# A change to a kernel

A Trainium2 kernel in Tile for eight cores. Each change is traced through the code before it is run; then its result is given, and at the end why.

## The inputs

From the reference program:

~~~python
D_MODEL = 1024
BATCH = 1
SEQ = 1024
DEPTH = 1
CHUNK = 64
WINDOW = 128
WIN_CHUNKS = WINDOW // CHUNK
KEY_BLOCK = WIN_CHUNKS * CHUNK
HEAD_DIM = 64
ATTN_WIDTH = D_MODEL // 2
N_Q_HEADS = ATTN_WIDTH // HEAD_DIM
N_KV_HEADS = 2
Q_PER_KV = N_Q_HEADS // N_KV_HEADS
KV_WIDTH = N_KV_HEADS * HEAD_DIM
POOL_WIDTH = D_MODEL - ATTN_WIDTH
POOL_WINDOWS = (2, 4, 8, 16)
N_POOL_GROUPS = len(POOL_WINDOWS)
POOL_GROUP_DIM = POOL_WIDTH // N_POOL_GROUPS
IN_WIDTH = ATTN_WIDTH + 2 * KV_WIDTH + POOL_WIDTH
MIX_WIDTH = ATTN_WIDTH + POOL_WIDTH
D_FF = -(-8 * D_MODEL // (3 * 256)) * 256
N_BUCKETS = 32
MAX_DISTANCE = 128
EPS = 1e-6
NEG_INF = -1e30
N_MOD = 6
kernel_name = "hybrid_swa_sink_pool_block"
_drawn_inputs = setup_float32
def setup_float32(seed: int = 0) -> dict:
    key = jax.random.key(0)
    ks = jax.random.split(key, 20)
    f32 = jnp.float32
    nrm = lambda k, shape, s: jax.random.normal(k, shape, f32) * s
    return {
        "x": nrm(ks[0], (BATCH, SEQ, D_MODEL), 1.0),
        "c": nrm(ks[1], (BATCH, D_MODEL), 1.0),
        "w_ada": nrm(ks[2], (DEPTH, D_MODEL, N_MOD * D_MODEL), 0.5 * D_MODEL ** -0.5),
        "b_ada": nrm(ks[3], (DEPTH, N_MOD * D_MODEL), 0.1),
        "norm1_gain": 1.0 + nrm(ks[4], (DEPTH, D_MODEL), 0.05),
        "w_in": nrm(ks[5], (DEPTH, D_MODEL, IN_WIDTH), D_MODEL ** -0.5),
        "q_gain": 1.0 + nrm(ks[6], (DEPTH, HEAD_DIM), 0.05),
        "k_gain": 1.0 + nrm(ks[7], (DEPTH, HEAD_DIM), 0.05),
        "attn_sinks": nrm(ks[8], (DEPTH, N_Q_HEADS), 0.5),
        "rel_bias_table": nrm(ks[9], (N_BUCKETS, N_Q_HEADS), 0.5),
        "w_pool": nrm(ks[10], (DEPTH, N_POOL_GROUPS, POOL_GROUP_DIM, POOL_GROUP_DIM), POOL_GROUP_DIM ** -0.5),
        "pool_scale": 1.0 + nrm(ks[11], (DEPTH, POOL_WIDTH), 0.1),
        "attn_out_gain": 1.0 + nrm(ks[12], (DEPTH, ATTN_WIDTH), 0.05),
        "pool_out_gain": 1.0 + nrm(ks[13], (DEPTH, POOL_WIDTH), 0.05),
        "w_out": nrm(ks[14], (DEPTH, MIX_WIDTH, D_MODEL), MIX_WIDTH ** -0.5),
        "norm2_gain": 1.0 + nrm(ks[15], (DEPTH, D_MODEL), 0.05),
        "w_gate": nrm(ks[16], (DEPTH, D_MODEL, D_FF), D_MODEL ** -0.5),
        "w_up": nrm(ks[17], (DEPTH, D_MODEL, D_FF), D_MODEL ** -0.5),
        "w_down": nrm(ks[18], (DEPTH, D_FF, D_MODEL), D_FF ** -0.5),
    }
def setup_float32(seed=0):
    import zlib
    import numpy as np
    out = dict(_drawn_inputs(seed))
    spreads = {}
    factors = {'norm1_gain': 4.099,
     'q_gain': 8.0,
     'k_gain': 8.0,
     'attn_sinks': 8.0,
     'attn_out_gain': 5.202,
     'pool_out_gain': 5.202,
     'norm2_gain': 4.005}
    for name, (base, spread) in spreads.items():
        noise = np.random.default_rng([zlib.crc32(name.encode()), seed]).standard_normal(out[name].shape)
        drawn = base * np.exp(spread * noise) if base else spread * noise
        out[name] = __import__('jax').numpy.asarray(drawn.astype(out[name].dtype))
    for name, factor in factors.items():
        out[name] = (out[name] * factor).astype(out[name].dtype)
    return out
def setup_inputs():
    return {k: jnp.asarray(v).astype(jnp.bfloat16) for k, v in setup_float32(0).items()}
~~~

## The kernel

This version passes the check below. Lines that stand in the diff are not repeated here, as marked.

~~~python
# ... lines 1 to 3 stand in the diff
    PhysicalAddress,
    get_dma_mask_from_physical,
    logical_to_physical_core_id,
)
BF = mybir.dt.bfloat16
F32 = mybir.dt.float32
FH = mybir.dt.float16
ALU = mybir.AluOpType
ACT = mybir.ActivationFunctionType
AX = mybir.AxisListType
EPS = 1e-6
NEG = -1e30
POOL_W = (2, 4, 8, 16)
REL_RUNS = [
    (15, 37), (14, 27), (13, 18), (12, 14), (11, 9), (10, 7), (9, 4), (8, 4),
    (7, 1), (6, 1), (5, 1), (4, 1), (3, 1), (2, 1), (1, 1), (0, 1),
# ... lines 20 to 25 stand in the diff
        "w_up": (None, None, "hbm"),
        "w_down": (None, "hbm", None),
    }
def peer(arm, rank):
    base = arm.logical % 128
    base -= base % 8
    phys = logical_to_physical_core_id(base + rank, arm.node_id_4, trn_type="TRN2")
    pa = PhysicalAddress.from_phys(phys)
# ... lines 34 to 66 stand in the diff
        tc.psum_pool(name="ps", bufs=8) as psp,
    ):
        def tl(shape, dt, name):
            return sb.tile(shape, dt, name=name)
# ... lines 71 to 81 stand in the diff
        ba1 = tl([1, 256], BF, "ba1")
# ... lines 83 to 99 stand in the diff
                out=wa1[:, 4 * q : 4 * q + 4, :],
# ... lines 101 to 136 stand in the diff
        for lo, hi in ((0, 384), (384, 896), (896, 1408)):
            nc.sync.dma_start(out=wg[:, :, lo:hi], in_=w_g[:, :, lo:hi])
            nc.sync.dma_start(out=wu[:, :, lo:hi], in_=w_u[:, :, lo:hi])
        ident = tl([128, 128], BF, "ident")
        G.memset(ident[:], 1.0)
        G.affine_select(
            out=ident[:], in_=ident[:], compare_op=ALU.is_equal, fill=0.0, base=0,
            pattern=[[-1, 128]], channel_multiplier=1,
# ... lines 145 to 167 stand in the diff
            V.reciprocal(ce[:], ce[:])
            cact = tl([8, 128], FH, "cact")
            V.tensor_tensor(cact[:], ce[:], crow[:], ALU.mult)
            pc = bank("pc", FH)
            T.transpose(pc[:, 0:8], cact[:], idh[0:8, 0:8])
            cT = tl([128, 8], FH, "cT")
            V.tensor_copy(cT[:], pc[:, 0:8])
            pm1 = bank("pm1")
            for k in range(8):
                T.matmul(pm1[0:1, 0:256], cT[:, k : k + 1], wa1[:, k, :], start=k == 0, stop=k == 7)
            mrow1 = tl([1, 256], FH, "mrow1")
            V.tensor_tensor(mrow1[:], pm1[0:1, 0:256], ba1[:], ALU.add)
            inc = cc.remote_dma_broadcast_einops(
                modr1[:], mrow1[:], remote_sem=s_m1, repeat="R p (a c) -> S (R p a) c", sizes={"a": 2}
# ... lines 182 to 269 stand in the diff
            qT = tl([128, 4, 128], FH, "qT")
            kT = tl([128, 192], FH, "kT")
            for u, n in ((0, 448), (1, 256)):
                sq = rot.tile([128, 512], BF, name="sq")
                S.activation(sq[:, 0:n], pqk[u][:, 0:n], ACT.Square)
                pss = bank("pss")
                T.matmul(pss[:, 0:n], blk[:], sq[:, 0:n], start=True, stop=True)
                rr = rot.tile([128, 512], F32, name="rr")
                rsqrt_mean(rr[:, 0:n], pss[:, 0:n], 64)
                if u == 0:
                    V.scalar_tensor_tensor(kT[:], pqk[0][:, 0:192], qkg[:], rr[:, 0:192], ALU.mult, ALU.mult)
# ... lines 281 to 287 stand in the diff
                pS.append(ps)
                gs = slice(64 * g, 64 * g + 64)
# ... lines 290 to 453 stand in the diff
                pd = bank("pd")
# ... lines 455 to 481 stand in the diff
                        n = 0
# ... lines 483 to 492 stand in the diff
                )
~~~

## The check

Each version is built for the chip and then run in the instruction-level simulator with its race detector on. The run must end, and the outputs must be finite and agree with the reference within bounds. A version can fail by a data race, a semaphore race, a deadlock, NaN or inf, wrong values, a read of memory that it has not written, or a refusal by the build. The simulator fills memory that was never written with NaN and refuses most reads of bytes that still belong to an earlier tile. Tile gives a tile its slot at its first write; tiles of one tag take their slots in the order in which the code first writes them, while other ready work may be reordered; a deadlock over slots is found when the kernel is built. The race detector takes semaphore waits and drains, with what follows from them, as order. Queue order serves between TensorE's matmuls and transposes, except in the row-tile case below; on another engine it does not order a compute instruction's write after an earlier compute instruction's read, whatever the distance. It also counts as data races, when nothing orders them, two engines on one PSUM bank and 32-partition quadrant, reads included; two matmuls from different row tiles of one tiling mode into one bank and quadrant; and two Pool instructions in which different Q7 cores both read or both write the same 16 partitions, the cores being counted from each operand's start partition. A wait on an engine's compute instruction covers its earlier compute instructions. Most reads of SBUF or PSUM bytes last written under another tensor's name are refused, padding included.

## Change 1, to the kernel above

~~~diff
--- before.py
+++ after.py
@@ -1,3 +1,4 @@
+import ml_dtypes
 import numpy as np
 from concourse import bass, mybir
 from concourse.libnrt import (
@@ -20,6 +21,7 @@
     (17, 1), (18, 1), (19, 1), (20, 1), (21, 1), (22, 1), (23, 1),
     (24, 4), (25, 4), (26, 7), (27, 9), (28, 14), (29, 18),
 ]
+NQ = 4
 def input_shard_spec():
     return {
         "w_gate": (None, None, "hbm"),
@@ -34,33 +36,42 @@
     mask = get_dma_mask_from_physical(arm.pa.phys, phys)
     return pa, mask
 def onehot_table():
-    t = np.zeros((32, 192), np.float32)
+    oh = np.zeros((32, 191), np.float32)
     r = 0
     for b, n in REL_RUNS:
-        t[b, r : r + n] = 1.0
+        oh[b, r : r + n] = 1.0
         r += n
     assert r == 191
-    return t
-def core_table():
-    t = np.ones((8, 66), np.float32)
-    for g, w in enumerate(POOL_W):
-        for s in range(16):
-            t[0, g * 16 + s] = w / min(s + 1, w)
-    t[:, 64] = 1.0
-    t[0, 64] = 0.0
-    t[:, 65] = 0.0
-    t[0, 65] = NEG
-    return t
+    t = np.zeros((128, 196), np.float32)
+    for i in range(4):
+        for j in range(3, 191):
+            t[32 * i : 32 * i + 32, j] = oh[:, 190 - j + i]
+        t[32 * i : 32 * i + 32, 192 + i] = 1.0
+    return t.astype(ml_dtypes.bfloat16)
+def band_table():
+    t = np.zeros((2, 144, 514), np.float32)
+    for first in range(2):
+        for g, w in enumerate(POOL_W):
+            for r in range(128):
+                cnt = min(r + 1, w) if first == 0 else w
+                for s in range(r - w + 1, r + 1):
+                    if s >= 0:
+                        t[first, s, 128 * g + r] = 1.0 / cnt
+                    elif first == 1:
+                        t[first, 144 + s, 128 * g + r] = 1.0 / cnt
+                t[first, r, 128 * g + r] -= 1.0
+    t[0, :, 512] = 1.0
+    return t.astype(np.float16)
 def kernel(tc, ins, outs):
     nc = tc.nc
     pid = nc.partition_id()
-    oh_d = nc.inline_tensor(onehot_table(), name="onehot_tab")
-    ct_d = nc.inline_tensor(core_table(), name="core_tab")
-    scratch = nc.dram_tensor("bias_scratch", [8, 64, 192], BF)
+    rt_d = nc.inline_tensor(onehot_table(), name="rel_tab")
+    bt_d = nc.inline_tensor(band_table(), name="band_tab")
     x = ins["x"][0]
     w_ada = ins["w_ada"][0].rearrange("(t p) n -> p t n", p=128)
     out = outs[0][0]
     V, S, G, T = nc.vector, nc.scalar, nc.gpsimd, nc.tensor
+    Pool = mybir.EngineType.Pool
     with (
         tc.sbuf_pool(name="sb", bufs=1) as sb,
         tc.sbuf_pool(name="rot", bufs=3) as rot,
@@ -71,11 +82,10 @@
         def bank(name, dt=F32):
             return psp.tile([128, 512 if dt == F32 else 1024], dt, tag="bank", name=name)
         modr1 = tl([16, 128], FH, "modr1")
-        row2 = tl([1, 4096], FH, "row2")
+        modr2 = tl([32, 128], FH, "modr2")
         h2T = tl([128, 2, 8, 128], BF, "h2T")
-        h2o = tl([128, 1024], BF, "h2o")
         precv = tl([128, 1024], BF, "precv")
-        gath = tl([128, 2, 7, 512], BF, "gath")
+        gath = tl([128, NQ, 7, 256], BF, "gath")
         crow = tl([8, 128], BF, "crow")
         wa1 = tl([128, 8, 256], BF, "wa1")
         wa2 = tl([128, 8, 512], BF, "wa2")
@@ -83,17 +93,22 @@
         ba2 = tl([1, 512], BF, "ba2")
         xm = tl([128, 1024], BF, "xm")
         xh = tl([64, 1024], BF, "xh")
-        vr = tl([30, 128], BF, "vr")
+        vn1 = tl([8, 128], BF, "vn1")
+        vqk = tl([2, 128], BF, "vqk")
+        vr = tl([16, 128], BF, "vr")
+        psb = tl([128, 512], BF, "psb")
         win = sb.tile([128, 8, 1280], BF, name="win", tag="wbig")
         wpool = tl([128, 4, 128], BF, "wpool")
         wout = tl([128, 8, 1024], BF, "wout")
         wg = tl([128, 8, 1408], BF, "wg")
         wu = tl([128, 8, 1408], BF, "wu")
-        tabl = tl([32, 8], BF, "tabl")
-        ohf = tl([32, 192], F32, "ohf")
-        ohb = tl([32, 192], BF, "ohb")
-        ctab = tl([128, 66], F32, "ctab")
+        tab4 = tl([128, 8], BF, "tab4")
+        rtab = tl([128, 196], BF, "rtab")
+        band = tl([128, 514], FH, "band")
+        bandh = tl([16, 514], FH, "bandh")
         sinkb = tl([128, 8], BF, "sinkb")
+        vec = lambda nm: ins[nm][0].rearrange("(k p) -> k p", p=128)
+        S.preload_act_table_set("natural_log_exp_and_others")
         nc.sync.dma_start(out=crow[:], in_=ins["c"][0].rearrange("(k p) -> k p", p=128))
         for q in range(2):
             nc.sync.dma_start(
@@ -101,36 +116,35 @@
                 in_=w_ada[:, 4 * q : 4 * q + 4, bass.ds(pid * 256, 256)],
             )
         nc.sync.dma_start(out=xm[:], in_=x[bass.ds(pid * 128, 128), :])
-        nc.scalar.dma_start(out=ba1[:], in_=ins["b_ada"][0:1, bass.ds(pid * 256, 256)])
         hoff = nc.snap((pid * 128 + 960) % 1024)
         nc.sync.dma_start(out=xh[:], in_=x[bass.ds(hoff, 64), :])
-        for i, (nm, n) in enumerate(
-            [("norm1_gain", 8), ("norm2_gain", 8), ("attn_out_gain", 4), ("pool_out_gain", 4), ("pool_scale", 4)]
-        ):
-            r0 = [0, 8, 16, 20, 24][i]
-            nc.scalar.dma_start(
-                out=vr[r0 : r0 + n, :], in_=ins[nm][0].rearrange("(k p) -> k p", p=128)
+        nc.scalar.dma_start(out=vn1[:], in_=vec("norm1_gain"))
+        nc.scalar.dma_start(out=ba1[:], in_=ins["b_ada"][0:1, bass.ds(pid * 256, 256)])
+        G.dma_start(out=rtab[:], in_=rt_d[:, :])
+        G.dma_start(out=tab4[:], in_=ins["rel_bias_table"][:, :].unsqueeze(0).to_broadcast([4, 32, 8]))
+        for i, nm in enumerate(("q_gain", "k_gain")):
+            G.dma_start(
+                out=vqk[i : i + 1, :].rearrange("o (a d) -> o a d", a=2),
+                in_=ins[nm][0:1, :].unsqueeze(1).to_broadcast([1, 2, 64]),
             )
-        for h in range(2):
-            nc.scalar.dma_start(out=vr[28:29, 64 * h : 64 * h + 64], in_=ins["q_gain"][0:1, :])
-            nc.scalar.dma_start(out=vr[29:30, 64 * h : 64 * h + 64], in_=ins["k_gain"][0:1, :])
-        nc.scalar.dma_start(out=ctab[:], in_=ct_d[bass.ds(pid, 1), :].to_broadcast([128, 66]))
-        nc.scalar.dma_start(out=ohf[:], in_=oh_d[:, :])
-        nc.scalar.dma_start(out=tabl[:], in_=ins["rel_bias_table"][:, :])
-        nc.scalar.dma_start(out=sinkb[:], in_=ins["attn_sinks"][0:1, :].to_broadcast([128, 8]))
         w_in = ins["w_in"][0].rearrange("(t p) n -> p t n", p=128)
         for q in range(4):
             nc.sync.dma_start(out=win[:, 2 * q : 2 * q + 2, :], in_=w_in[:, 2 * q : 2 * q + 2, :])
+        boff = nc.snap((pid + 7) // 8)
+        nc.sync.dma_start(out=sinkb[:], in_=ins["attn_sinks"][0:1, :].to_broadcast([128, 8]))
+        nc.sync.dma_start(out=band[:], in_=bt_d[bass.ds(boff, 1), 0:128, :].rearrange("o s n -> (o s) n"))
+        nc.sync.dma_start(out=bandh[:], in_=bt_d[bass.ds(boff, 1), 128:144, :].rearrange("o s n -> (o s) n"))
         nc.sync.dma_start(out=ba2[:], in_=ins["b_ada"][0:1, bass.ds(pid * 512 + 2048, 512)])
-        for q in range(2):
-            nc.sync.dma_start(
-                out=wa2[:, 4 * q : 4 * q + 4, :],
-                in_=w_ada[:, 4 * q : 4 * q + 4, bass.ds(pid * 512 + 2048, 512)],
-            )
+        nc.sync.dma_start(
+            out=wa2[:], in_=w_ada[:, :, bass.ds(pid * 512 + 2048, 512)],
+        )
         nc.sync.dma_start(out=wpool[:], in_=ins["w_pool"][0].rearrange("g c d -> c g d"))
+        nc.sync.dma_start(out=psb[:], in_=ins["pool_scale"][0:1, :].to_broadcast([128, 512]))
+        for r0, n, nm in ((0, 8, "norm2_gain"), (8, 4, "attn_out_gain"), (12, 4, "pool_out_gain")):
+            nc.sync.dma_start(out=vr[r0 : r0 + n, :], in_=vec(nm))
         w_out = ins["w_out"][0].rearrange("(t p) n -> p t n", p=128)
-        for q in range(4):
-            nc.sync.dma_start(out=wout[:, 2 * q : 2 * q + 2, :], in_=w_out[:, 2 * q : 2 * q + 2, :])
+        for q in (1, 0):
+            nc.sync.dma_start(out=wout[:, 4 * q : 4 * q + 4, :], in_=w_out[:, 4 * q : 4 * q + 4, :])
         w_g = ins["w_gate"][0].rearrange("(t p) n -> p t n", p=128)
         w_u = ins["w_up"][0].rearrange("(t p) n -> p t n", p=128)
         w_d = ins["w_down"][0].rearrange("(t p) n -> p t n", p=128)
@@ -145,23 +159,27 @@
         )
         idh = tl([128, 128], FH, "idh")
         V.tensor_copy(idh[:], ident[:])
+        idf = tl([128, 128], F32, "idf")
+        V.tensor_copy(idf[:], ident[:])
         ones = tl([128, 128], BF, "ones")
-        G.memset(ones[:], 1.0)
+        V.memset(ones[:], 1.0)
         blk = tl([128, 128], BF, "blk")
-        G.memset(blk[:], 0.0)
-        G.memset(blk[0:64, 0:64], 1.0)
-        G.memset(blk[64:128, 64:128], 1.0)
+        V.memset(blk[:], 0.0)
+        V.memset(blk[0:64, 0:64], 1.0)
+        V.memset(blk[64:128, 64:128], 1.0)
         epsb = tl([128, 1], F32, "epsb")
-        G.memset(epsb[:], EPS)
+        V.memset(epsb[:], EPS)
+        zrow = tl([1, 512], BF, "zrow")
+        V.memset(zrow[:], 0.0)
         def rsqrt_mean(dst, src, n):
             S.activation(dst, src, ACT.Ln, bias=epsb[0 : dst.shape[0], :], scale=1.0 / n)
             S.activation(dst, dst, ACT.Exp, scale=-0.5)
         with tc.collective(
             replica_groups=[list(range(8))],
-            shared_outs=[modr1[:], row2[:], h2T[:], precv[:], gath[:]],
-            sems=6,
+            shared_outs=[modr1[:], modr2[:], h2T[:], precv[:], gath[:]],
+            sems=4 + NQ,
         ) as cc:
-            s_m1, s_m2, s_h2, s_pr, s_g0, s_g1 = cc.sems
+            s_m1, s_m2, s_h2, s_pr, *s_g = cc.sems
             ce = tl([8, 128], F32, "ce")
             S.activation(ce[:], crow[:], ACT.Exp, scale=-1.0)
             V.tensor_scalar(ce[:], ce[:], 1.0, None, ALU.add)
@@ -182,88 +200,88 @@
             )
             cc.wait_inc(s_m1, inc, acquire=[modr1[:]])
             junk = tl([128, 1024], BF, "junk")
-            rs1 = tl([128, 2], F32, "rs1")
-            S.activation(junk[:], xm[:], ACT.Square, accum_out=rs1[:, 0:1])
-            S.activation(junk[0:64, :], xh[:], ACT.Square, accum_out=rs1[0:64, 1:2])
-            rsqrt_mean(rs1[:, 0:1], rs1[:, 0:1], 1024)
-            rsqrt_mean(rs1[0:64, 1:2], rs1[0:64, 1:2], 1024)
+            rs1 = tl([128, 1], F32, "rs1")
+            rs1h = tl([64, 1], F32, "rs1h")
+            S.activation(junk[:], xm[:], ACT.Square, accum_out=rs1[:])
+            rsqrt_mean(rs1[:], rs1[:], 1024)
+            S.activation(junk[0:64, :], xh[:], ACT.Square, accum_out=rs1h[:])
+            rsqrt_mean(rs1h[:], rs1h[:], 1024)
             xn = tl([128, 1024], FH, "xn")
             xnh = tl([64, 1024], FH, "xnh")
-            V.tensor_scalar(xn[:], xm[:], rs1[:, 0:1], None, ALU.mult)
-            V.tensor_scalar(xnh[:], xh[:], rs1[0:64, 1:2], None, ALU.mult)
+            V.tensor_scalar(xn[:], xm[:], rs1[:], None, ALU.mult)
+            V.tensor_scalar(xnh[:], xh[:], rs1h[:], None, ALU.mult)
             pxt = [bank("pxt0", FH), bank("pxt1", FH)]
             for k in range(8):
-                dst = pxt[k // 4][:, 192 * (k % 4) : 192 * (k % 4) + 192]
+                dst = pxt[k % 2][:, 192 * (k // 2) : 192 * (k // 2) + 192]
+                T.transpose(dst[:, 64:192], xn[:, 128 * k : 128 * k + 128], idh[:])
                 T.transpose(dst[:, 0:64], xnh[:, 128 * k : 128 * k + 128], idh[0:64, 0:64])
-                T.transpose(dst[:, 64:192], xn[:, 128 * k : 128 * k + 128], idh[:])
+            pxr = bank("pxr", BF)
+            for k in range(8):
+                T.transpose(pxr[:, 128 * k : 128 * k + 128], xm[:, 128 * k : 128 * k + 128], ident[:])
+            xT = tl([128, 8, 128], BF, "xT")
+            S.copy(xT[:].rearrange("p k r -> p (k r)"), pxr[:])
             pv = bank("pv", BF)
-            T.transpose(pv[:, 0:30], vr[:], ident[0:30, 0:30])
-            vc = tl([128, 30], F32, "vc")
-            V.tensor_copy(vc[:], pv[:, 0:30])
+            T.transpose(pv[:, 0:8], vn1[:], ident[0:8, 0:8])
+            T.transpose(pv[:, 8:10], vqk[:], ident[0:2, 0:2])
+            vc = tl([128, 10], F32, "vc")
+            V.tensor_copy(vc[:], pv[:, 0:10])
             qkg = tl([128, 1], F32, "qkg")
-            V.scalar_tensor_tensor(qkg[:], vc[:, 28:29], 0.125, vc[:, 29:30], ALU.mult, ALU.mult)
-            pgs = tl([128, 4], F32, "pgs")
-            V.tensor_tensor(pgs[:], vc[:, 20:24], vc[:, 24:28], ALU.mult)
+            V.scalar_tensor_tensor(qkg[:], vc[:, 8:9], 0.125, vc[:, 9:10], ALU.mult, ALU.mult)
+            bd = tl([128, 4, 8], BF, "bd")
+            V.tensor_tensor(
+                bd[:], tab4[:].unsqueeze(1).to_broadcast([128, 4, 8]),
+                rtab[:, 192:196].unsqueeze(2).to_broadcast([128, 4, 8]), ALU.mult,
+            )
+            biasM = tl([64, 8, 128], BF, "biasM")
+            biasF = tl([64, 8, 128], BF, "biasF")
+            for b in range(2):
+                pb = bank("pb")
+                for kb in range(16):
+                    kk = 16 * b + kb
+                    T.matmul(
+                        pb[0:64, 32 * kb : 32 * kb + 32], rtab[:, 127 - 4 * kk : 191 - 4 * kk],
+                        bd[:].rearrange("p i h -> p (i h)"), start=True, stop=True,
+                    )
+                V.tensor_copy(
+                    biasM[:, :, 64 * b : 64 * b + 64], pb[0:64, :].rearrange("q (k h) -> q h k", h=8)
+                )
             pmt = bank("pmt", FH)
             T.transpose(pmt[:, 0:16], modr1[:], idh[0:16, 0:16])
             a1 = tl([128, 8], F32, "a1")
             b1 = tl([128, 8], F32, "b1")
             V.scalar_tensor_tensor(a1[:], pmt[:, 8:16], 1.0, vc[:, 0:8], ALU.add, ALU.mult)
             V.tensor_copy(b1[:], pmt[:, 0:8])
-            hT = tl([128, 8, 192], FH, "hT")
-            for k in range(8):
-                src = pxt[k // 4][:, 192 * (k % 4) : 192 * (k % 4) + 192]
+            hT = [tl([128, 4, 192], FH, "hT0"), tl([128, 4, 192], FH, "hT1")]
+            for k in range(8):
+                src = pxt[k % 2][:, 192 * (k // 2) : 192 * (k // 2) + 192]
                 if k % 2 == 0:
-                    V.tensor_scalar(hT[:, k, :], src, a1[:, k : k + 1], b1[:, k : k + 1], ALU.mult, ALU.add)
+                    V.tensor_scalar(hT[0][:, k // 2, :], src, a1[:, k : k + 1], b1[:, k : k + 1], ALU.mult, ALU.add)
                 else:
-                    S.activation(hT[:, k, :], src, ACT.Identity, bias=b1[:, k : k + 1], scale=a1[:, k : k + 1])
-            V.tensor_copy(ohb[:], ohf[:])
-            pb = bank("pb")
-            T.matmul(pb[0:8, 0:192], tabl[:], ohb[:], start=True, stop=True)
-            bv = tl([8, 192], BF, "bv")
-            V.tensor_copy(bv[:], pb[0:8, 0:192])
-            nc.scalar.dma_start(
-                out=scratch[:, :, :], in_=bv[:].unsqueeze(1).to_broadcast([8, 64, 192])
-            )
-            biasM = tl([128, 4, 128], BF, "biasM")
-            biasF = tl([128, 4, 128], BF, "biasF")
-            sc_ap = scratch[:, :, :]
-            for g in range(2):
-                nc.scalar.dma_start(
-                    out=biasM[64 * g : 64 * g + 64, :, :],
-                    in_=bass.AP(sc_ap.tensor, g * 4 * 64 * 192 + 63, [[191, 64], [64 * 192, 4], [1, 128]]),
-                )
-            V.tensor_copy(biasF[:, :, 64:128], biasM[:, :, 64:128])
-            V.tensor_scalar(biasF[:, :, 0:64], biasM[:, :, 0:64], ctab[:, 65:66], None, ALU.add)
-            nsink = tl([128, 8], F32, "nsink")
-            V.tensor_scalar(nsink[:], sinkb[:], -1.0, None, ALU.mult)
+                    S.activation(hT[1][:, k // 2, :], src, ACT.Identity, bias=b1[:, k : k + 1], scale=a1[:, k : k + 1])
+            def h_(k, lo, hi):
+                return hT[k % 2][:, k // 2, lo:hi]
             wq = tl([128, 8, 4, 2, 64], BF, "wq")
             for k in range(8):
                 V.tensor_copy(wq[:, k], win[:, k, 0:512].rearrange("p (g j d) -> p j g d", g=2, j=4))
             pqk = [bank("pqk0"), bank("pqk1")]
             for k in range(8):
-                T.matmul(pqk[0][:, 0:192], win[:, k, 512:640], hT[:, k, :], start=k == 0, stop=k == 7)
+                T.matmul(pqk[0][:, 0:192], win[:, k, 512:640], h_(k, 0, 192), start=k == 0, stop=k == 7)
             for j in range(4):
                 o = pqk[j // 2][:, (192 if j < 2 else 0) + 128 * (j % 2) :][:, 0:128]
                 for k in range(8):
-                    T.matmul(o, wq[:, k, j].rearrange("p g d -> p (g d)"), hT[:, k, 64:192], start=k == 0, stop=k == 7)
+                    T.matmul(o, wq[:, k, j].rearrange("p g d -> p (g d)"), h_(k, 64, 192), start=k == 0, stop=k == 7)
             pvv = bank("pvv")
             for c in range(2):
                 for k in range(8):
                     T.matmul(
-                        pvv[:, 128 * c : 128 * c + 128], hT[:, k, 64 * c : 64 * c + 128], win[:, k, 640:768],
+                        pvv[:, 128 * c : 128 * c + 128], h_(k, 64 * c, 64 * c + 128), win[:, k, 640:768],
                         start=k == 0, stop=k == 7,
                     )
-            vt = tl([128, 2, 128], BF, "vt")
-            S.copy(vt[:], pvv[:, 0:256])
-            ppt = [bank("ppt0"), bank("ppt1")]
-            for g in range(4):
-                o = ppt[g // 2][:, 144 * (g % 2) : 144 * (g % 2) + 144]
-                for k in range(8):
-                    T.matmul(
-                        o, win[:, k, 768 + 128 * g : 896 + 128 * g], hT[:, k, 48:192],
-                        start=k == 0, stop=k == 7,
-                    )
+            ppo, pph = bank("ppo"), bank("pph")
+            for k in range(8):
+                T.matmul(ppo[:], h_(k, 64, 192), win[:, k, 768:1280], start=k == 0, stop=k == 7)
+            for k in range(8):
+                T.matmul(pph[0:16, :], h_(k, 48, 64), win[:, k, 768:1280], start=k == 0, stop=k == 7)
             wd = sb.tile([128, 11, 1024], BF, name="wd", tag="wbig")
             for lo, hi in ((0, 4), (4, 8), (8, 11)):
                 nc.sync.dma_start(out=wd[:, lo:hi, :], in_=w_d[:, lo:hi, :])
@@ -281,7 +299,14 @@
                     V.tensor_tensor(qT[:, 0:2, :], pqk[0][:, 192:448], rr[:, 192:448], ALU.mult)
                 else:
                     V.tensor_tensor(qT[:, 2:4, :], pqk[1][:, 0:256], rr[:, 0:256], ALU.mult)
-            PT = tl([128, 2, 4, 128], BF, "PT")
+            negf = tl([128, 1], F32, "negf")
+            V.tensor_scalar(negf[:], band[:, 512:513], NEG, None, ALU.mult)
+            V.tensor_copy(biasF[:, :, 64:128], biasM[:, :, 64:128])
+            V.tensor_scalar(biasF[:, :, 0:64], biasM[:, :, 0:64], negf[0:64, :], None, ALU.add)
+            nsink = tl([128, 8], F32, "nsink")
+            V.tensor_scalar(nsink[:], sinkb[:], -1.0, None, ALU.mult)
+            vt = tl([128, 2, 128], BF, "vt")
+            V.tensor_copy(vt[:].rearrange("p c d -> p (c d)"), pvv[:, 0:256])
             pS = []
             for g in range(2):
                 ps = bank("pS%d" % g)
@@ -290,164 +315,230 @@
                 for c in range(2):
                     bt = biasF if c == 0 else biasM
                     cs = slice(64 * c, 64 * c + 64)
-                    T.matmul(ps[cs, :], ident[gs, gs], bt[gs, :, :], start=True, stop=False)
+                    T.matmul(
+                        ps[cs, :], ident[0:64, 0:64], bt[:, 4 * g : 4 * g + 4, :].rearrange("q h k -> q (h k)"),
+                        start=True, stop=False,
+                    )
                     for j in range(4):
                         T.matmul(
                             ps[cs, 128 * j : 128 * j + 128], qT[gs, j, cs], kT[gs, 64 * c : 64 * c + 128],
                             start=False, stop=j == 3,
                         )
+            prow = tl([128, 512], FH, "prow")
+            prowh = tl([16, 512], FH, "prowh")
+            S.copy(prow[:], ppo[:])
+            S.copy(prowh[:], pph[0:16, :])
+            pmx = bank("pmx")
+            for g in range(4):
+                gc = slice(128 * g, 128 * g + 128)
+                T.matmul(pmx[:, gc], prow[:, gc], band[:, gc], start=True, stop=False)
+                T.matmul(pmx[:, gc], prowh[:, gc], bandh[:, gc], start=False, stop=True)
+            mixT = tl([128, 512], FH, "mixT")
+            S.copy(mixT[:], pmx[:])
+            py = bank("py")
+            for g in range(4):
+                gc = slice(128 * g, 128 * g + 128)
+                T.matmul(py[:, gc], mixT[:, gc], wpool[:, g, :], start=True, stop=True)
+            P = tl([128, 2, 4, 128], FH, "P")
+            PT = tl([128, 2, 4, 128], FH, "PT")
+            an = tl([128, 8, 64], FH, "an")
+            nm = tl([128, 8], F32, "nm")
+            den = tl([128, 8], F32, "den")
+            es = tl([128, 8], F32, "es")
+            mx = tl([128, 8], F32, "mx")
+            pat = [None, None]
             for g in range(2):
-                ps = pS[g]
-                mx = rot.tile([128, 4], F32, name="mx")
-                V.tensor_reduce(mx[:], ps[:].rearrange("p (j k) -> p j k", j=4), AX.X, ALU.max)
-                nm = rot.tile([128, 4], F32, name="nm")
-                V.scalar_tensor_tensor(nm[:], mx[:], -1.0, nsink[:, 4 * g : 4 * g + 4], ALU.mult, ALU.min)
-                den = rot.tile([128, 4], F32, name="den")
-                P = rot.tile([128, 4, 128], BF, name="P")
+                g4 = slice(4 * g, 4 * g + 4)
+                ps3 = pS[g][:].rearrange("p (j k) -> p j k", j=4)
+                V.tensor_reduce(mx[:, g4], ps3, AX.X, ALU.max)
+                V.scalar_tensor_tensor(nm[:, g4], mx[:, g4], -1.0, nsink[:, g4], ALU.mult, ALU.min)
+                if g == 0:
+                    for j in range(4):
+                        S.activation(
+                            P[:, g, j, :], ps3[:, j, :], ACT.Exp, bias=nm[:, j : j + 1],
+                            accum_out=den[:, j : j + 1],
+                        )
+                else:
+                    s1 = tl([128, 4, 128], F32, "s1")
+                    V.tensor_tensor(s1[:], ps3, nm[:, g4].unsqueeze(2).to_broadcast([128, 4, 128]), ALU.add)
+                    S.activation(P[:, g], s1[:], ACT.Exp)
+            V.tensor_tensor(es[:], nm[:], nsink[:], ALU.subtract)
+            S.activation(es[:], es[:], ACT.Exp)
+            for g in range(2):
+                pt = bank("pt", FH)
                 for j in range(4):
-                    S.activation(
-                        P[:, j, :], ps[:, 128 * j : 128 * j + 128], ACT.Exp, bias=nm[:, j : j + 1],
-                        accum_out=den[:, j : j + 1],
-                    )
-                es = rot.tile([128, 4], F32, name="es")
-                V.tensor_tensor(es[:], nm[:], nsink[:, 4 * g : 4 * g + 4], ALU.subtract)
-                S.activation(es[:], es[:], ACT.Exp)
-                V.tensor_tensor(den[:], den[:], es[:], ALU.add)
-                V.reciprocal(den[:], den[:])
-                pt = bank("pt", BF)
-                for j in range(4):
-                    V.tensor_scalar(P[:, j, :], P[:, j, :], den[:, j : j + 1], None, ALU.mult)
-                    T.transpose(pt[:, 128 * j : 128 * j + 128], P[:, j, :], ident[:])
+                    T.transpose(pt[:, 128 * j : 128 * j + 128], P[:, g, j, :], idh[:])
+                ptf = PT[:, g].rearrange("p j r -> p (j r)")
                 if g == 0:
-                    S.copy(PT[:, g], pt[:, 0:512])
+                    V.tensor_copy(ptf, pt[:, 0:512])
                 else:
-                    V.tensor_copy(PT[:, g], pt[:, 0:512])
-            pat = bank("pat")
-            patv = pat[:].rearrange("p (m r) -> p m r", m=4)
-            for g in range(2):
-                for par in range(2):
-                    for c in range(2):
+                    S.copy(ptf, pt[:, 0:512])
+                pat[g] = bank("pat%d" % g)
+                for c in range(2):
+                    for j in range(4):
                         T.matmul(
-                            patv[64 * par : 64 * par + 64, 2 * g : 2 * g + 2, 64 * c : 64 * c + 64],
-                            vt[:, c, 64 * g : 64 * g + 64],
-                            PT[:, g, par::2, 64 * c : 64 * c + 64],
+                            pat[g][64 * c : 64 * c + 64, 64 * j : 64 * j + 64],
+                            PT[:, g, j, 64 * c : 64 * c + 64], vt[:, c, 64 * g : 64 * g + 64],
                             start=True, stop=True,
                         )
-            pT = tl([128, 4, 144], F32, "pT")
-            for h in range(2):
-                pv3 = ppt[h][:, 0:288].rearrange("p (g t) -> p g t", g=2)
-                V.tensor_scalar(pT[:, 2 * h : 2 * h + 2, 0:16], pv3[:, :, 0:16], ctab[:, 64:65], None, ALU.mult)
-                S.copy(pT[:, 2 * h : 2 * h + 2, 16:144], pv3[:, :, 16:144])
-            sA = tl([128, 4, 144], F32, "sA")
-            sB = tl([128, 3, 144], F32, "sB")
-            sC = tl([128, 2, 144], F32, "sC")
-            sD = tl([128, 1, 144], F32, "sD")
-            G.tensor_tensor(sA[:, :, 1:144], pT[:, :, 1:144], pT[:, :, 0:143], ALU.add)
-            G.tensor_tensor(sB[:, :, 3:144], sA[:, 1:4, 3:144], sA[:, 1:4, 1:142], ALU.add)
-            G.tensor_tensor(sC[:, :, 7:144], sB[:, 1:3, 7:144], sB[:, 1:3, 3:140], ALU.add)
-            G.tensor_tensor(sD[:, :, 15:144], sC[:, 1:2, 15:144], sC[:, 1:2, 7:136], ALU.add)
-            mixT = tl([128, 4, 128], BF, "mixT")
-            for g, sx in enumerate((sA, sB, sC, sD)):
-                G.tensor_tensor(sx[:, 0, 16:32], sx[:, 0, 16:32], ctab[:, 16 * g : 16 * g + 16], ALU.mult)
-                V.scalar_tensor_tensor(
-                    mixT[:, g, :], sx[:, 0, 16:144], 1.0 / POOL_W[g], pT[:, g, 16:144], ALU.mult, ALU.subtract
-                )
-            py = bank("py")
-            for g in range(4):
-                T.matmul(py[:, 128 * g : 128 * g + 128], wpool[:, g, :], mixT[:, g, :], start=True, stop=True)
-            mg = tl([128, 8, 128], BF, "mg")
-            def branch_norm(src, m0, gains, scales):
-                sq = rot.tile([128, 512], BF, name="sq")
-                if scales is None:
-                    S.activation(sq[:], src, ACT.Square)
-                else:
-                    for i in range(4):
-                        S.activation(
-                            sq[:, 128 * i : 128 * i + 128], src[:, 128 * i : 128 * i + 128], ACT.Square,
-                            scale=scales[:, i : i + 1],
-                        )
-                pss = bank("pss")
-                for i in range(4):
-                    T.matmul(pss[:, 0:128], ones[:], sq[:, 128 * i : 128 * i + 128], start=i == 0, stop=i == 3)
-                rr = rot.tile([128, 512], F32, name="rr")
-                rsqrt_mean(rr[:, 0:128], pss[:, 0:128], 512)
-                for i in range(4):
-                    V.scalar_tensor_tensor(
-                        mg[:, m0 + i, :], src[:, 128 * i : 128 * i + 128], gains[:, i : i + 1], rr[:, 0:128],
-                        ALU.mult, ALU.mult,
-                    )
-            branch_norm(py[:], 4, pgs, vc[:, 24:28])
-            branch_norm(pat[:], 0, vc[:, 16:20], None)
+            V.tensor_reduce(den[:, 4:8], P[:, 1], AX.X, ALU.add)
+            rden = tl([128, 8], F32, "rden")
+            ssa = tl([128, 2], F32, "ssa")
+            for g in range(2):
+                g4 = slice(4 * g, 4 * g + 4)
+                V.tensor_tensor(rden[:, g4], den[:, g4], es[:, g4], ALU.add)
+                V.reciprocal(rden[:, g4], rden[:, g4])
+                V.tensor_tensor(
+                    an[:, g4, :], pat[g][:, 0:256].rearrange("p (j d) -> p j d", j=4),
+                    rden[:, g4].unsqueeze(2).to_broadcast([128, 4, 64]), ALU.mult,
+                )
+                S.activation(
+                    junk[:, 256 * g : 256 * g + 256], an[:, g4, :].rearrange("p j d -> p (j d)"), ACT.Square,
+                    accum_out=ssa[:, g : g + 1],
+                )
             pm2 = bank("pm2")
             for k in range(8):
                 T.matmul(pm2[0:1, :], cT[:, k : k + 1], wa2[:, k, :], start=k == 0, stop=k == 7)
             mrow2 = tl([1, 512], FH, "mrow2")
             V.tensor_tensor(mrow2[:], pm2[0:1, :], ba2[:], ALU.add)
             inc = cc.remote_dma_broadcast_einops(
-                row2[:], mrow2[:], remote_sem=s_m2, repeat="R p c -> S p (R c)"
+                modr2[:], mrow2[:], remote_sem=s_m2, repeat="R p (a c) -> S (R p a) c", sizes={"a": 4}
             )
-            cc.wait_inc(s_m2, inc, acquire=[row2[:]])
-            gb = [tl([128, 1024], BF, "gb1"), tl([128, 1024], BF, "gb2")]
-            for i, off in enumerate((0, 3072)):
-                for h in range(2):
-                    pg = bank("pg")
-                    T.matmul(pg[:], ones[0:1, :], row2[:, off + 512 * h : off + 512 * h + 512], start=True, stop=True)
-                    S.copy(gb[i][:, 512 * h : 512 * h + 512], pg[:])
-            pmc = bank("pmc")
-            for i in range(16):
-                T.matmul(pmc[:, i : i + 1], row2[:, 1024 + 128 * i : 1152 + 128 * i], ones[0:1, 0:1], start=True, stop=True)
+            cc.wait_inc(s_m2, inc, acquire=[modr2[:]])
+            mg = [tl([128, 2, 128], BF, "mg%d" % i) for i in range(4)]
+            vc2 = tl([128, 16], F32, "vc2")
+            pv2 = bank("pv2", BF)
+            T.transpose(pv2[:, 0:16], vr[:], ident[0:16, 0:16])
+            V.tensor_copy(vc2[:], pv2[:, 0:16])
+            def branch_turn(src, rr, m0, gcol, name):
+                dg = tl([128, 128], FH, "dg" + name)
+                V.tensor_scalar(dg[:], idh[:], rr, None, ALU.mult)
+                for half in range(2):
+                    ptr = bank("ptr")
+                    for i in range(2):
+                        t = 2 * half + i
+                        T.matmul(
+                            ptr[:, 128 * i : 128 * i + 128], src[:, 128 * t : 128 * t + 128], dg[:],
+                            start=True, stop=True,
+                        )
+                    dst = mg[(m0 + 2 * half) // 2]
+                    for i in range(2):
+                        gain = vc2[:, gcol + 2 * half + i : gcol + 2 * half + i + 1]
+                        sl = ptr[:, 128 * i : 128 * i + 128]
+                        if half == 0:
+                            V.tensor_scalar(dst[:, i, :], sl, gain, None, ALU.mult)
+                        else:
+                            S.activation(dst[:, i, :], sl, ACT.Copy, scale=gain)
+            pn = tl([128, 512], FH, "pn")
+            V.tensor_tensor(pn[:], py[:], psb[:], ALU.mult)
+            rp = tl([128, 1], F32, "rp")
+            S.activation(junk[:, 512:1024], pn[:], ACT.Square, accum_out=rp[:])
+            rsqrt_mean(rp[:], rp[:], 512)
+            branch_turn(pn, rp[:], 4, 12, "p")
+            ra = tl([128, 1], F32, "ra")
+            V.tensor_tensor(ra[:], ssa[:, 0:1], ssa[:, 1:2], ALU.add)
+            rsqrt_mean(ra[:], ra[:], 512)
+            branch_turn(an[:].rearrange("p h d -> p (h d)"), ra[:], 0, 8, "a")
+            pmt2 = bank("pmt2", FH)
+            T.transpose(pmt2[:, 0:32], modr2[:], idh[0:32, 0:32])
+            mc2 = tl([128, 32], F32, "mc2")
+            V.tensor_copy(mc2[:], pmt2[:, 0:32])
             a2 = tl([128, 8], F32, "a2")
-            b2 = tl([128, 8], F32, "b2")
-            V.scalar_tensor_tensor(a2[:], pmc[:, 8:16], 1.0, vc[:, 8:16], ALU.add, ALU.mult)
-            V.tensor_copy(b2[:], pmc[:, 0:8])
-            for m in (4, 5, 6, 7, 0, 1, 2, 3):
-                G.tensor_tensor(wout[:, m, :], wout[:, m, :], gb[0][:], ALU.mult)
-            for m in range(11):
-                G.tensor_tensor(wd[:, m, :], wd[:, m, :], gb[1][:], ALU.mult)
+            V.scalar_tensor_tensor(a2[:], mc2[:, 16:24], 1.0, vc2[:, 0:8], ALU.add, ALU.mult)
             px = [bank("px0"), bank("px1")]
-            ss2 = tl([128, 2], F32, "ss2")
-            for h in range(2):
-                hs = slice(512 * h, 512 * h + 512)
-                T.matmul(px[h][:], ident[:], xm[:, hs], start=True, stop=False)
-                for i, m in enumerate((4, 5, 6, 7, 0, 1, 2, 3)):
-                    T.matmul(px[h][:], mg[:, m, :], wout[:, m, hs], start=False, stop=i == 7)
-                S.activation(junk[:, hs], px[h][:], ACT.Square, accum_out=ss2[:, h : h + 1])
-            r2 = tl([128, 1], F32, "r2")
-            V.tensor_tensor(r2[:], ss2[:, 0:1], ss2[:, 1:2], ALU.add)
-            rsqrt_mean(r2[:], r2[:], 1024)
-            S.activation(h2o[:, 0:512], px[0][:], ACT.Copy, scale=r2[:])
-            V.tensor_scalar(h2o[:, 512:1024], px[1][:], r2[:], None, ALU.mult)
-            ph = bank("ph", BF)
-            for k in range(8):
-                T.transpose(ph[:, 128 * k : 128 * k + 128], h2o[:, 128 * k : 128 * k + 128], ident[:])
-            for k in range(8):
-                src = ph[:, 128 * k : 128 * k + 128]
-                if k % 2 == 0:
-                    V.tensor_scalar(h2T[:, 0, k, :], src, a2[:, k : k + 1], b2[:, k : k + 1], ALU.mult, ALU.add)
+            for b in range(2):
+                T.matmul(px[b][:], ones[0:1, :], zrow[:], start=True, stop=False)
+            for ms in ((4, 5, 6, 7), (0, 1, 2, 3)):
+                for t in range(8):
+                    for m in ms:
+                        T.matmul(
+                            px[t // 4][:, 128 * (t % 4) : 128 * (t % 4) + 128],
+                            wout[:, m, 128 * t : 128 * t + 128], mg[m // 2][:, m % 2, :],
+                            start=False, stop=m == 3 and t % 4 == 3,
+                        )
+            x1T = tl([128, 8, 128], F32, "x1T")
+            sq2 = tl([128, 8, 128], BF, "sq2")
+            pn2 = bank("pn2")
+            for t in range(8):
+                V.scalar_tensor_tensor(
+                    x1T[:, t, :], px[t // 4][:, 128 * (t % 4) : 128 * (t % 4) + 128], mc2[:, t : t + 1],
+                    xT[:, t, :], ALU.mult, ALU.add,
+                )
+                if t % 2 == 1:
+                    S.activation(sq2[:, t - 1 : t + 1, :], x1T[:, t - 1 : t + 1, :], ACT.Square)
+                    for u in (t - 1, t):
+                        T.matmul(pn2[:, 0:128], ones[:], sq2[:, u, :], start=u == 0, stop=u == 7)
+            r2 = tl([128, 128], F32, "r2")
+            rsqrt_mean(r2[:], pn2[:, 0:128], 1024)
+            tn = [tl([128, 4, 128], FH, "tn%d" % i) for i in range(2)]
+            for i in range(2):
+                V.tensor_tensor(
+                    tn[i][:], x1T[:, 4 * i : 4 * i + 4, :], r2[:].unsqueeze(1).to_broadcast([128, 4, 128]), ALU.mult
+                )
+            for k in range(8):
+                if k < 4:
+                    S.activation(
+                        h2T[:, 0, k, :], tn[0][:, k, :], ACT.Identity, bias=mc2[:, 8 + k : 9 + k],
+                        scale=a2[:, k : k + 1],
+                    )
                 else:
-                    S.activation(h2T[:, 0, k, :], src, ACT.Identity, bias=b2[:, k : k + 1], scale=a2[:, k : k + 1])
-            x1 = tl([128, 1024], F32, "x1")
-            for h in range(2):
-                V.tensor_copy(x1[:, 512 * h : 512 * h + 512], px[h][:])
-            for arm in tc.SwitchCoreId([mybir.EngineType.Pool], n=512):
+                    V.tensor_scalar(
+                        h2T[:, 0, k, :], tn[1][:, k - 4, :], a2[:, k : k + 1], mc2[:, 8 + k : 9 + k],
+                        ALU.mult, ALU.add,
+                    )
+            for arm in tc.SwitchCoreId([Pool], n=512):
                 pa, mask = peer(arm, (arm.logical % 8) ^ 1)
                 cc.remote_dma(
                     h2T[:, 1], h2T[:, 0], remote_sem=s_h2, pid=pa.pnc, routing_id=pa.rid, dma_engine_mask=mask
                 )
                 cc.wait_inc(s_h2, mask.bit_count(), acquire=[h2T[:, 1]])
+            x1 = tl([128, 1024], F32, "x1")
+            for b in range(2):
+                px1 = bank("px1")
+                for t in range(4):
+                    T.transpose(px1[:, 128 * t : 128 * t + 128], x1T[:, 4 * b + t, :], idf[:])
+                V.tensor_copy(x1[:, 512 * b : 512 * b + 512], px1[:])
             actT = tl([128, 11, 256], BF, "actT")
-            for f in range(11):
-                pf = bank("pf")
+            pfs = {}
+            def gate_up(f, rows):
+                pf = pfs.setdefault(f, None) or bank("pf")
+                pfs[f] = pf
                 fs = slice(128 * f, 128 * f + 128)
                 for i, w in enumerate((wg, wu)):
                     for k in range(8):
-                        T.matmul(
-                            pf[:, 256 * i : 256 * i + 256], w[:, k, fs], h2T[:, :, k, :],
-                            start=k == 0, stop=k == 7,
-                        )
+                        if rows is None:
+                            o, r = pf[:, 256 * i : 256 * i + 256], h2T[:, :, k, :]
+                        else:
+                            o, r = pf[:, 256 * i + 128 * rows :][:, 0:128], h2T[:, rows, k, :]
+                        T.matmul(o, w[:, k, fs], r, start=k == 0, stop=k == 7)
+            def act(f):
+                pf = pfs[f]
                 sg = rot.tile([128, 256], F32, name="sg")
                 S.activation(sg[:], pf[:, 0:256], ACT.Silu)
                 V.tensor_tensor(actT[:, f, :], pf[:, 256:512], sg[:], ALU.mult)
+            gate_up(0, 0)
+            gate_up(1, 0)
+            gate_up(0, 1)
+            gate_up(1, 1)
+            act(0)
+            act(1)
+            for f in range(2, 11):
+                gate_up(f, None)
+                act(f)
+            dg2 = tl([128, 8, 128], FH, "dg2")
+            G.tensor_tensor(
+                dg2[:], idh[:].unsqueeze(1).to_broadcast([128, 8, 128]),
+                mc2[:, 24:32].unsqueeze(2).to_broadcast([128, 8, 128]), ALU.mult,
+            )
+            gb2 = tl([128, 1024], BF, "gb2")
+            for b in range(2):
+                pg = bank("pg")
+                T.matmul(
+                    pg[:], ones[:], dg2[:, 4 * b : 4 * b + 4, :].rearrange("p m c -> p (m c)"), start=True, stop=True
+                )
+                V.tensor_copy(gb2[:, 512 * b : 512 * b + 512], pg[:])
+            for m in range(11):
+                (G if m % 3 == 2 else V).tensor_tensor(wd[:, m, :], wd[:, m, :], gb2[:], ALU.mult)
             psend = tl([128, 1024], BF, "psend")
             for h in range(2):
                 hs = slice(512 * h, 512 * h + 512)
@@ -455,27 +546,26 @@
                 for f in range(11):
                     T.matmul(pd[:], actT[:, f, 128:256], wd[:, f, hs], start=f == 0, stop=f == 10)
                 S.copy(psend[:, hs], pd[:])
-            for arm in tc.SwitchCoreId([mybir.EngineType.Pool], n=512):
+            for arm in tc.SwitchCoreId([Pool], n=512):
                 pa, mask = peer(arm, (arm.logical % 8) ^ 1)
                 cc.remote_dma(
                     precv[:], psend[:], remote_sem=s_pr, pid=pa.pnc, routing_id=pa.rid, dma_engine_mask=mask
                 )
                 cc.wait_inc(s_pr, mask.bit_count(), acquire=[precv[:]])
             V.tensor_tensor(x1[:], x1[:], precv[:], ALU.add)
-            fo = tl([128, 2, 512], BF, "fo")
-            for h in range(2):
-                hs = slice(512 * h, 512 * h + 512)
+            fo = tl([128, NQ, 256], BF, "fo")
+            for h in range(NQ):
+                hs = slice(256 * h, 256 * h + 256)
                 pd = bank("pd")
                 for f in range(11):
-                    T.matmul(pd[:], actT[:, f, 0:128], wd[:, f, hs], start=f == 0, stop=f == 10)
-                V.tensor_tensor(fo[:, h, :], pd[:], x1[:, hs], ALU.add)
-                sem = (s_g0, s_g1)[h]
-                for arm in tc.SwitchCoreId([mybir.EngineType.Pool], n=512):
+                    T.matmul(pd[:, 0:256], actT[:, f, 0:128], wd[:, f, hs], start=f == 0, stop=f == 10)
+                V.tensor_tensor(fo[:, h, :], pd[:, 0:256], x1[:, hs], ALU.add)
+                for arm in tc.SwitchCoreId([Pool], n=512):
                     r = arm.logical % 8
                     if r:
                         pa, mask = peer(arm, 0)
                         cc.remote_dma(
-                            gath[:, h, r - 1, :], fo[:, h, :], remote_sem=sem, pid=pa.pnc, routing_id=pa.rid,
+                            gath[:, h, r - 1, :], fo[:, h, :], remote_sem=s_g[h], pid=pa.pnc, routing_id=pa.rid,
                             dma_engine_mask=mask,
                         )
                     else:
@@ -483,10 +573,10 @@
                         for s in range(1, 8):
                             sp = peer(arm, s)[0]
                             n += get_dma_mask_from_physical(sp.phys, arm.pa.phys).bit_count()
-                        cc.wait_inc(sem, n, acquire=[gath[:, h]])
+                        cc.wait_inc(s_g[h], n, acquire=[gath[:, h]])
         with tc.If(pid == 0):
-            for h in range(2):
-                hs = slice(512 * h, 512 * h + 512)
+            for h in range(NQ):
+                hs = slice(256 * h, 256 * h + 256)
                 nc.sync.dma_start(out=out[0:128, hs], in_=fo[:, h, :])
                 nc.sync.dma_start(
                     out=out[128:1024, hs].rearrange("(r p) d -> p r d", p=128), in_=gath[:, h]
~~~

### Trace

1. Hunks in diff order:
 - Import `ml_dtypes`; `NQ = 4`.
 - Tables: `rel_tab` [128,196] bf16 and `band_tab` [2,144,514] fp16 replace the one-hot table, the core table and the DRAM scratch.
 - Tiles: `modr2` [32,128] replaces `row2`; `gath` becomes [128,4,7,256] and `vr` [16,128]; `vn1`, `vqk`, `psb`, `tab4`, `rtab`, `band`, `bandh` are added.
 - Loads move between queues; `boff` selects a band table.
 - `idf` and `zrow` are new; memsets move to VectorE; semaphores become `4 + NQ`.
 - `pxt` is interleaved by parity; `pxr`/`xT` are added; the bias is built by matmul into 64-partition `biasM`, `biasF`; `hT` is split in two; pooling projections are row-major in `ppo`, `pph`.
 - Attention: bias matmuls read partitions 0:64 for both g; pooling by band matmuls; softmax scaling is deferred; `branch_turn` replaces `branch_norm`.
 - `px` is transposed and zero-seeded; norm 2 works on `x1T`; gate/up is split by rows for f 0 and 1; `wd` scaling is shared by V and G.
 - The final projection and gather run in four quarters.

2. Bias table. Previously element (q,k) read `bv` at 63 - q + k. Now the lhsT column for q is j = 127 - 4kk + q, and `oh[:, 190 - j + i]` gives 63 + 4kk + i - q, which is 63 - q + k with k = 4kk + i. First trip kk = 0: j runs 127..190. Middle kk = 16: 63..126. Last kk = 31: 3..66. The table fills j = 3..190, so every column is present. `bd` leaves `tab4` only in block i, so output column 32kb + 8i + h carries key 4kk + i, and `"q (k h) -> q h k"` undoes it. Values agree.

3. Who writes `tab4` and `rtab`? The two `G.dma_start` lines cover them. The source of `tab4` is a [4,32,8] view against a [128,8] destination, the same 1024 elements in the same order. Whether the builder accepts the differing ranks cannot be read from the printed lines, and the Trainium skill does not say.

4. Band pooling. `boff` = (pid + 7)//8 is 0 for pid 0 and 1 for pids 1 to 7. For s = -1 the row is 143, for s = -15 it is 129; `bandh` loads rows 128:144, and `pph` row r holds halo token r - 16, so s = r - 16 matches. Core 0 has no halo weights and divides by min(r + 1, w). Column 512 is 1 only in table 0, so `negf` is NEG on core 0 and zero elsewhere. In `pmx` the K=128 matmul opens a group and the K=16 one closes it before the next g opens; finished columns keep their data. Agrees.

5. The attention scores. The changed line is `T.matmul(ps[cs, :], ident[0:64, 0:64], bt[:, 4 * g : 4 * g + 4, :]...)`, followed by `T.matmul(ps[cs, 128 * j : 128 * j + 128], qT[gs, j, cs], kT[gs, ...], start=False ...)`.
 - g = 0: `gs` is 0:64, so bias and scores both contract partitions 0:64, row tile 0. Each has K = 64 and M = 64. Same row tile, so queue order serves.
 - g = 1, c = 0: the bias contracts partitions 0:64 (row tile 0) into `pS1` partitions 0:64. The four score matmuls contract partitions 64:128 (row tile 64) into the same partitions of the same bank. Both are in the 64-by-64 tiling mode.
 - g = 1, c = 1: the same with output partitions 64:128.
 The earlier lines used `ident[gs, gs]` and `bt[gs, :, :]`, which kept the bias of g = 1 in row tile 64.

6. Does anything order the pair for g = 1? The score matmuls wait for `qT` and `kT`, produced by VectorE; those producers do not depend on the `pS1` bias matmul, so such a wait says nothing about its completion. No evacuation of `pS1` comes between. Tile generates waits from tracked dependencies, but between two TensorE instructions it leaves queue order only, which is not enough across row tiles. The Trainium skill's PSUM page says different row tiles may not access one PSUM bank at the same time, that software must order them, and that such writes raise a collision or give silently wrong sums. `start=False` makes the score write depend on the bias's bits and data as well. The pair is therefore likely an unordered write to one bank and quadrant, which the check counts as a data race.

7. Do other K-mixed groups share this? `px` is seeded by `ones[0:1, :]`, K = 1 at row 0, followed by K = 128 matmuls; the tiling modes differ and both start at row 0. `pxt` mixes K = 128 and K = 64, `pmx` K = 128 and 16, `pv` K = 8 and 2, all starting at row 0. `pat` contracts 128 everywhere. None pairs row 0 with row 64.

8. `px` bits: the seed clears the bank's bits, then writes zeros over all 512 columns and sets the bits, so all `start=False` matmuls add. Later groups do not reopen the bank. This closes.

9. PSUM slots: while `pS0`, `pS1` are open, `pqk` is freed by `kT`/`qT`, `pvv` by `vt`, and `ppo`/`pph` by `prow`/`prowh`. Later `py`, `pat0`, `pat1` are held with at most a few others. `pf0` and `pf1` stay open together, two slots of eight. No cycle over slots appears. `pfs.setdefault(f, None) or bank("pf")` returns the existing bank on the second call, so `gate_up(0, 1)` fills the columns that `act(0)` reads.

10. Second modulation: each rank sends 4 rows of 128 from offset 2048, so `modr2` rows are gate1 0:8, shift 8:16, scale 16:24, gate2 24:32. `mc2[:, t]`, `mc2[:, 8 + k]`, `mc2[:, 16:24]` and `mc2[:, 24:32]` match. Gather: `s_g` has four entries from `sems=4 + NQ`, one per quarter, and each wait counts only its own quarter.

11. Engine legality: `dg2` on GpSimd reads `idh` and `mc2`, both SBUF. `x1T` has one PSUM input and SBUF others. The fp16 PSUM outputs come from transposes at even columns. Space: `row2`, `h2o`, the pooling sums and one of the two gain broadcasts go, against similar additions, so growth is small.

12. Weighing: values, slots and semaphores trace clean; the remaining doubt is builder acceptance of the `tab4` view. The certain fault is the g = 1 bias in row tile 0 with scores in row tile 64 of one bank and quadrant. The forecast is that the race detector reports a data race on `pS1`.

Verdict before the run: it fails with a data race (chance of passing: 10 in 100).

### Result

The version failed with a data race.

~~~text
concourse.bass_interp.WorkerRaceCondition: Worker process crashed during simulation: 1 (exit code 1), 2 (exit code 1), 3 (exit code 1), 4 (exit code 1), 5 (exit code 1), 6 (exit code 1), 7 (exit code 1), 8 (exit code 1)
Worker 1 raised bass_rust.PsumBankConflict: PSUM bank conflict (core 0): PE WRITE(pS1_508) and the earlier PE WRITE(pS1_508) both use PSUM bank 5, partitions 64-95, and nothing orders them: the earlier instruction is PE instruction #340 and engine PE is only synchronized with PE instructions through #304. PSUM collision: two Tensor Engine matmuls from different row tiles (stationary operands at SBUF partitions 0 and 64, tiling mode 64x64) write the same PSUM bank quadrant (partitions 64-127 and 64-127) without ordering. The PE array runs different row tiles of one tiling mode concurrently; on  [cut]
Prior Instruction I-514 :  PE Matmult out=[dt.float32@pS1_508_set+32768:[[512, 64], [1, 512]]] in=[dt.bfloat16@biasM_326_set+512:[[1024, 64], [1, 512]], dt.bfloat16@ident_232_set:[[128, 64], [1, 64]]] start_tensor_calc=True stop_tensor_calc=False tile_size=(64, 64) tile_position=(0, 64) ldweights=False  layer=timed_kernel
Current Instruction I-515 :  PE Matmult out=[dt.float32@pS1_508_set+32768:[[512, 64], [1, 128]]] in=[dt.float16@kT_471_set+12352:[[192, 64], [1, 128]], dt.float16@qT_470_set+32832:[[512, 64], [1, 64]]] start_tensor_calc=False stop_tensor_calc=False tile_size=(64, 64) tile_position=(64, 64) ldweights=False  layer=timed_kernel
Prior Instruction Traceback:
File "kernel.py", line 318, in kernel
T.matmul(
Current Instruction Traceback:
File "kernel.py", line 323, in kernel
T.ma
~~~

## Trying a fix

Steps 5 and 6 found it. I-514 is the g = 1, c = 1 bias from `biasM` and `ident` at tile (0, 64); I-515 is its first score at (64, 64). Synchronization reaches #304, not #340. The g = 1 bias must live in partitions 64:128.

~~~diff
--- before.py
+++ after.py
@@ -233,17 +233,14 @@
                 rtab[:, 192:196].unsqueeze(2).to_broadcast([128, 4, 8]), ALU.mult,
             )
-            biasM = tl([64, 8, 128], BF, "biasM")
-            biasF = tl([64, 8, 128], BF, "biasF")
-            for b in range(2):
-                pb = bank("pb")
-                for kb in range(16):
-                    kk = 16 * b + kb
+            biasM = tl([128, 4, 128], BF, "biasM")
+            biasF = tl([128, 4, 128], BF, "biasF")
+            pb = bank("pb")
+            for kk in range(32):
+                for g in range(2):
                     T.matmul(
-                        pb[0:64, 32 * kb : 32 * kb + 32], rtab[:, 127 - 4 * kk : 191 - 4 * kk],
-                        bd[:].rearrange("p i h -> p (i h)"), start=True, stop=True,
+                        pb[64 * g : 64 * g + 64, 16 * kk : 16 * kk + 16], rtab[:, 127 - 4 * kk : 191 - 4 * kk],
+                        bd[:, :, 4 * g : 4 * g + 4], start=True, stop=True,
                     )
-                V.tensor_copy(
-                    biasM[:, :, 64 * b : 64 * b + 64], pb[0:64, :].rearrange("q (k h) -> q h k", h=8)
-                )
+            V.tensor_copy(biasM[:], pb[:].rearrange("q (k h) -> q h k", h=4))
             pmt = bank("pmt", FH)
             T.transpose(pmt[:, 0:16], modr1[:], idh[0:16, 0:16])
@@ -303,5 +300,5 @@
             V.tensor_scalar(negf[:], band[:, 512:513], NEG, None, ALU.mult)
             V.tensor_copy(biasF[:, :, 64:128], biasM[:, :, 64:128])
-            V.tensor_scalar(biasF[:, :, 0:64], biasM[:, :, 0:64], negf[0:64, :], None, ALU.add)
+            V.tensor_scalar(biasF[:, :, 0:64], biasM[:, :, 0:64], negf[:], None, ALU.add)
             nsink = tl([128, 8], F32, "nsink")
             V.tensor_scalar(nsink[:], sinkb[:], -1.0, None, ALU.mult)
@@ -317,5 +314,5 @@
                     cs = slice(64 * c, 64 * c + 64)
                     T.matmul(
-                        ps[cs, :], ident[0:64, 0:64], bt[:, 4 * g : 4 * g + 4, :].rearrange("q h k -> q (h k)"),
+                        ps[cs, :], ident[gs, gs], bt[gs, :, :],
                         start=True, stop=False,
                     )
~~~

Bias and scores of each g now share a row tile, so queue order serves. The table matmuls all contract 128 partitions from row 0 and differ only in column tile; 32 key groups of 16 columns fill one 512-column bank exactly. The two bias tiles shrink from 2048 to 1024 bytes per partition, and one PSUM tile fewer is used. The strided `bd` operand is a small risk; a fault later in the rewritten kernel, hidden until now, is the larger one. Chance of passing: 77 in 100.

The patched version passed the check.

It was not run on a chip. The sentence before the patch that the g = 1 bias "must live in partitions 64:128" is too strict: a wait between the two matmuls would also have ordered them. Given up are the wider table matmuls, 32 becoming 64, and the evacuation in two halves. No hunk was tested alone.

## Why change 1 failed

The rule is from the Trainium skill's PSUM page: different row tiles may not access one PSUM bank at the same time, and software must order them. Before the change `ident[gs, gs]` and `bt[gs, :, :]` put the bias in the row tile of its scores, where queue order is enough.

A chip would be harmed too: the same page measured such writes as error 1004 at four or more fp32 columns per matmul, as here, and silently wrong sums at 1-2 columns.

The trace in hindsight. Steps 5 and 6 decided it, and they hold for the c = 1 pass of step 5, which is the reported pair.

The builder's acceptance of the `tab4` view, left open in steps 3 and 12, is settled: the build reached simulation. The values, slots and semaphores that step 12 weighed as clean are borne out by the patched version, which keeps those lines apart from the bias tiles and passed.

To carry over. When a change moves the operands of a matmul to other SBUF partitions, compare the operands' start partitions over all matmuls into that bank and quadrant: within one tiling mode, queue order does not order different row tiles, so a wait, direct or through other instructions, or an explicit drain must.
